# A change to a kernel

A Trainium2 kernel in Tile. Each change is traced through the code before it is run; then its result is given, and at the end why.

## The inputs

From the reference program:

~~~python
D_MODEL = 2048
BATCH = 1
SEQ = 256
DEPTH = 1
CHUNK = 64
N_META = 16
Q_BLOCK = 128
N_BRANCH = 2
BRANCH_WIDTH = D_MODEL // 2
HD_A = 128
H_A = BRANCH_WIDTH // HD_A
KV_A = H_A // 2
ROT_A = HD_A // 4
H_IDX = D_MODEL // 128
D_IDX = 64
ROT_IDX = D_IDX // 4
TOPK_MAX = 256
DK_B = 128
H_B = BRANCH_WIDTH // DK_B
DV_B = BRANCH_WIDTH // H_B
ROPE_THETA = 500000.0
EPS = 1e-6
SPLIT_SIZES = (H_A * HD_A, KV_A * HD_A, KV_A * HD_A, BRANCH_WIDTH,
               H_IDX * D_IDX, D_IDX, H_IDX,
               H_B * DK_B, H_B * DK_B, H_B * DV_B, BRANCH_WIDTH,
               N_BRANCH * D_MODEL)
N_IN = sum(SPLIT_SIZES)
GRID_W = 64
CTX_LEN = 256
D_MIX = D_MODEL
HEAD_DIM = 128
NA_WIDTH = D_MIX // 2
NA_HEADS = NA_WIDTH // HEAD_DIM
NA_KH = 8
NA_KW = 16
FN_WIDTH = D_MIX // 4
FN_GROUPS = 4
FN_GROUP_DIM = FN_WIDTH // FN_GROUPS
HY_WIDTH = D_MIX - NA_WIDTH - FN_WIDTH
HY_ORDER = 2
HY_BANDS = 16
HY_EMB = 1 + 2 * HY_BANDS
HY_FILTER_HIDDEN = 64
HY_FAST_DECAY = 0.3
def setup_inputs(seed=0):
    out = dict(first_inputs(seed))
    for name, value in second_inputs(seed + 1).items():
        if name != "x":
            out[name + "_2"] = value
    return out
def setup_inputs(seed=0):
    import zlib
    import numpy as np
    out = dict(_drawn_inputs(seed))
    spreads = {}
    factors = {'hgrn_lb_logits': 8.0,
     'norm_g': 4.465,
     'q_norm_g': 8.0,
     'k_norm_g': 8.0,
     'idx_k_norm_g': 8.0,
     'hgrn_out_norm_g': 21.387,
     'norm1_g_2': 39.354,
     'norm2_g_2': 38.294,
     'na_rpb_2': 200.0,
     'hy_conv_b_2': 200.0,
     'hy_b1_2': 8.0,
     'hy_b2_2': 8.0,
     'hy_freq_2': 8.0,
     'hy_bias_2': 37.088,
     'mix_norm_g_2': 200.0,
     'ffn_conv_b_2': 54.655,
     'final_norm_g_2': 20.584}
    for name, (base, spread) in spreads.items():
        noise = np.random.default_rng([zlib.crc32(name.encode()), seed]).standard_normal(out[name].shape)
        drawn = base * np.exp(spread * noise) if base else spread * noise
        out[name] = jnp.asarray(drawn.astype(out[name].dtype))
    for name, factor in factors.items():
        out[name] = (out[name] * factor).astype(out[name].dtype)
    return out
~~~

## The kernel

This version passes the check below. Parts that the changes do not touch are left out, as marked.

~~~python
import math
from contextlib import ExitStack
import numpy as np
import concourse.bass as bass
from concourse import mybir
F32 = mybir.dt.float32
F32R = mybir.dt.float32r
I32 = mybir.dt.int32
AF = mybir.ActivationFunctionType
OP = mybir.AluOpType
AX = mybir.AxisListType
PSUM = bass.MemoryType.PSUM
DRAM = bass.MemoryType.DRAM
D = 2048
KT = 16
T = 256
NM = 16
TT = T + NM
EPS = 1e-6
NEG_ADM = -2.0e38
NEG_SEL = -3.0e38
NEG = -3.0e38
RSQRT_MAGIC = float(0x5F3759DF)
HD_SCALE = 128.0 ** -0.5
W_IDX = 16.0 ** -0.5 * 64.0 ** -0.5
TWO_PI = 2.0 * math.pi
# ... lines 27 to 29 left out
RMAGIC = 1.5 * 2.0 ** 23
def _ws(w):
    k, c = w.shape
    return np.ascontiguousarray(w.reshape(k // 128, 128, c // 128, 128).transpose(2, 1, 0, 3))
def _as(w, piece):
    k, c = w.shape
    return np.ascontiguousarray(w.reshape(k // 128, 128, c // piece, piece).transpose(2, 1, 0, 3))
def _pk(v):
    return np.asarray(v).reshape(-1, 128).T
def _rep(v, n):
    return np.broadcast_to(np.asarray(v).reshape(1, -1), (n, v.size))
def _xt(x):
    t, c = x.shape
    return np.ascontiguousarray(x.T.reshape(c // 128, 128, t).transpose(1, 0, 2))
def _rope(rot):
    f = np.float32
    inv = np.power(f(500000.0), -np.arange(0, rot, 2, dtype=f) / f(rot)).astype(f)
    ang = (np.arange(TT, dtype=f)[:, None] * inv[None, :]).astype(f)
    return np.cos(ang.astype(np.float64)).astype(f), np.sin(ang.astype(np.float64)).astype(f)
# ... lines 49 to 99 left out
    lo, hi = math.log(1e-2) / 1.5, math.log(1e-2) / 0.3
# ... lines 101 to 104 left out
_VEC = {}
def _vecs(p):
    off = 0
    cols = []
    for name, a in p:
        a = np.asarray(a)
        _VEC[name] = (off, a.shape[1])
        off += a.shape[1]
        cols.append(a)
    return np.ascontiguousarray(np.concatenate(cols, 1))
def _rpb(r):
    n = r.shape[0]
    out = np.full((n, 128, 2, T), NEG, np.float32)
    col = np.arange(64)
    start = np.clip(col - 8, 0, 48)
    q = np.arange(T)
    qr, qc = q // 64, q % 64
    ok = (qc[None, :] >= start[qc][:, None]) & (qc[None, :] < start[qc][:, None] + 16)
    qi, ki = np.nonzero(ok)
    vals = r[:, qr[ki] - qr[qi] + 7, qc[ki] - qc[qi] + 15]
    out[:, qi % 128, qi // 128, ki] = vals
    return out
# ... lines 127 to 182 left out
NSLOT = 28
RAWB, ARB, HB, LB, T5B, T2B, U2B, PMB = 4, 1, 3, 3, 3, 5, 8, 4
POOL_SHARE = 0.3
class _Prog:
    def __init__(self, ctx, tc, d, taps=()):
        self.tc, self.nc, self.d, self.taps = tc, tc.nc, d, taps
        pool = lambda name, bufs, **kw: ctx.enter_context(tc.tile_pool(name=name, bufs=bufs, **kw))
# ... lines 190 to 208 left out
        self.rate = 0.0
    def name(self, s):
        self.uid += 1
        return f"{s}{self.uid}"
    def slot(self, shape, dt=F32):
        return self.slots.tile(shape, dt, tag="s", name=self.name("s"))
    def chans(self, nb):
        ts = [self.slot([128, 4, T]) for _ in range((nb + 3) // 4)]
        return ts, lambda b: ts[b // 4][:, b % 4]
    def highlow(self, nk, n=T):
        ts = [self.slot([128, 2, 2, n], F32R) for _ in range((nk + 1) // 2)]
        return ts, lambda k: ts[k // 2][:, k % 2]
    def T5(self, n=512, dt=F32, p=128):
        return self.t5.tile([p, n], dt, tag="t5", name=self.name("t5"))
    def T2(self, n=T, dt=F32, p=128):
        return self.t2.tile([p, n], dt, tag="t2", name=self.name("t2"))
    def U2(self, n=T, dt=F32, p=128):
        return self.u2.tile([p, n], dt, tag="u2", name=self.name("u2"))
    def S(self, n, tag, dt=F32, p=128, bufs=None):
        return self.sm.tile([p, n], dt, tag=tag, name=self.name(tag))
    def PM(self):
        return self.pm.tile([128, 512], F32, tag="pm", name=self.name("pm"))
    def PA(self):
        return self.pa.tile([128, 512], F32, tag="pa", name=self.name("pa"))
    def tap(self, name, ap):
        if name in self.taps:
            self.nc.gpsimd.dma_start(self.d["tap_" + name], ap)
    def vec(self, name, j=None, n=1):
        o, c = _VEC[name]
        if j is None:
            return self.vt[:, o:o + c]
        return self.vt[:, o + j:o + j + n]
    def mm(self, out, lhsT, rhs, start, stop):
        self.nc.tensor.matmul(out, lhsT, rhs, start=start, stop=stop, skip_group_check=True)
    def split(self, ap, n):
        nc = self.nc
        raw = self.wraw.tile([128, n], F32, tag="raw", name=self.name("raw"))
        nc.sync.dma_start(raw, ap)
        h = self.wh.tile([128, n], F32R, tag="h", name=self.name("h"))
        l = self.wl.tile([128, n], F32R, tag="l", name=self.name("l"))
# ... lines 249 to 257 left out
    def tick(self):
        if self.bg is None:
            return
        self.credit += self.rate
        while self.credit >= 1.0:
            self.credit -= 1.0
            if next(self.bg, None) is None:
                self.bg = None
                return
    def drain(self, key):
        while key not in self.done:
            next(self.bg)
    def ws(self, w, nkt, x, full=False):
        ps = self.PM()
        k0 = 0
        while k0 < nkt:
            n = min(8, nkt - k0)
            h, l = self.split(w[:, k0:k0 + n, :].rearrange("p a b -> p (a b)"), n * 128)
            for part, wt in ((0, h), (1, l)):
                for j in range(n):
                    k = k0 + j
                    wv = wt[:, j * 128:(j + 1) * 128]
                    xk = x(k)
                    first = part == 0 and k == 0
                    last = part == 1 and k == nkt - 1
                    if full:
                        self.mm(ps[:, :TT], wv, xk[:, 0], first, last)
                        if part == 0:
                            self.mm(ps[:, :TT], wv, xk[:, 1], False, False)
                    elif part == 0:
                        self.mm(ps[:, :].rearrange("p (a b) -> p a b", a=2), wv, xk, first, False)
                    else:
                        self.mm(ps[:, :T], wv, xk[:, 0], False, last)
            k0 += n
        return ps
    def as_(self, w, n, x, meta=None):
        ps = [self.PM() for _ in range(3 if meta is not None else 2)]
        for k0 in range(0, KT, 2):
            h, l = self.split(w[:, k0:k0 + 2, :].rearrange("p a b -> p (a b)"), 2 * n)
            for part, wt in ((0, h), (1, l)):
                for j in range(2):
# ... lines 299 to 301 left out
                    first = part == 0 and k == 0
                    last = part == 1 and k == KT - 1
                    for m in range(2):
                        self.mm(ps[m][:, :n], xk[:, 0, 128 * m:128 * m + 128], wv, first, last)
                        if part == 0:
                            self.mm(ps[m][:, :n], xk[:, 1, 128 * m:128 * m + 128], wv, False, False)
                    if meta is not None:
                        mk = meta[:, k, :]
                        if part == 0:
                            self.mm(ps[2][:48, :n], mk[:, :48], wv, first, False)
                        else:
                            self.mm(ps[2][:NM, :n], mk[:, :NM], wv, False, last)
        return ps
    def meta_out(self, ps, n, out):
        tmp = self.T5(n, p=NM)
        self.nc.scalar.copy(tmp, ps[32:48, :n])
        self.nc.vector.tensor_tensor(out, ps[:NM, :n], tmp, OP.add)
    def half2(self, ps, scale=None):
        tmp = self.T2()
        if scale is None:
            self.nc.scalar.copy(tmp, ps[:, T:])
        else:
            self.nc.scalar.activation(tmp, ps[:, T:], AF.Copy, scale=scale)
        return tmp
    def evac(self, ps, out):
        tmp = self.half2(ps)
        self.nc.vector.tensor_tensor(out, ps[:, :T], tmp, OP.add)
    def put_hl(self, dst, src):
        self.nc.scalar.copy(dst[:, 0], src)
        self.nc.vector.tensor_tensor(dst[:, 1], src, dst[:, 0].bitcast(F32), OP.subtract)
    def rsqrt(self, out, ssum, n, inv, p=128):
        nc = self.nc
        big = n > TT
        mk = (lambda dt=F32: self.T5(n, dt, p)) if big else (
            (lambda dt=F32: self.U2(n, dt, p)) if n > 32 else (lambda dt=F32: self.S(n, "rs", dt, p)))
        v = mk()
        nc.vector.tensor_scalar(v, ssum, inv, EPS, OP.mult, OP.add)
        ii = mk(I32)
        nc.vector.tensor_scalar(ii, v.bitcast(I32), 1, None, OP.arith_shift_right)
        nc.vector.tensor_scalar(out.bitcast(I32), ii, -1.0, RSQRT_MAGIC, OP.mult, OP.add)
        nc.vector.tensor_scalar(v, v, -0.5, None, OP.mult)
        t = mk()
        for _ in range(3):
            nc.vector.tensor_tensor(t, out, out, OP.mult)
            nc.vector.tensor_tensor(t, t, v, OP.mult)
            nc.vector.scalar_tensor_tensor(out, t, 1.5, out, OP.add, OP.mult)
    def transpose(self, out, in_, p=128):
        self.nc.tensor.transpose(out, in_, self.ident[:p, :p])
    def setup(self):
        nc, d = self.nc, self.d
        self.xs = []
        for q in range(4):
            t = self.slot([128, 4, TT])
            nc.sync.dma_start(t, d["xT"][:, 4 * q:4 * q + 4])
            self.xs.append(t)
        nv = d["vec"].shape[1]
        self.vt = self.const.tile([128, nv], F32, name="vt")
        nc.gpsimd.dma_start(self.vt, d["vec"])
        self.ident = self.const.tile([128, 128], F32, name="ident")
        nc.gpsimd.dma_start(self.ident, d["ident"])
        self.ones = self.const.tile([128, 128], F32, name="ones")
        nc.vector.memset(self.ones, 1.0)
        self.misc = self.slot([128, 1008])
        self.rope, self.rows = self.misc[:, 0:144], self.misc[:, 144:464]
        nc.gpsimd.dma_start(self.misc[:, 0:464], d["tabs"])
        self.mod = self.const.tile([128, 96], F32, name="mod")
        self.modc = self.const.tile([128, 32], F32, name="modc")
        m, e0, e1 = (self.const.tile([128, 8], F32, name=f"lb{i}") for i in range(3))
        self.fa = self.const.tile([128, 8], F32, name="fa")
        self.fb = self.const.tile([128, 8], F32, name="fb")
        l0, l1 = self.vec("l0"), self.vec("l1")
        nc.vector.tensor_tensor(m, l0, l1, OP.max)
        nc.vector.tensor_tensor(e0, l0, m, OP.subtract)
        nc.vector.tensor_tensor(e1, l1, m, OP.subtract)
        nc.scalar.activation(e0, e0, AF.Exp)
        nc.scalar.activation(e1, e1, AF.Exp)
# ... lines 378 to 382 left out
        self.cs = self.const.tile([128, 32], F32, name="cs")
        o, _ = _VEC["c"]
        cc = self.vt[:, o:o + 32]
        th = self.const.tile([128, 32], F32, name="csth")
# ... lines 387 to 392 left out
    def ada(self):
        nc, d = self.nc, self.d
        yield 1
        for ch in range(12):
            ctx = ch < 4
            acc = self.aacc.tile([128, 1024], F32, tag="acc", name=self.name("acc"))
            accc = None
            if ctx:
                accc = self.slot([128, 1024])
            for k in range(KT):
                raw = self.araw.tile([128, 1024], F32, tag="ar", name=self.name("ar"))
                nc.sync.dma_start(raw, d["w_ada"][ch, k])
                for a, o in ((acc, 0), (accc, 16)):
                    if a is None:
                        continue
                    c = self.cs[:, o + k:o + k + 1]
                    if k == 0:
                        nc.vector.tensor_scalar(a, raw, c, None, OP.mult)
                    else:
                        nc.vector.scalar_tensor_tensor(a, raw, c, a, OP.mult, OP.add)
                if k == KT - 1:
                    o, _ = _VEC["ada_b"]
                    for a, dst in ((acc, self.mod), (accc, self.modc)):
                        if a is None:
                            continue
                        ps = self.PA()
                        for j in range(8):
                            self.mm(ps[:, j:j + 1], a[:, j * 128:(j + 1) * 128], self.ones[:, 0:1], True, True)
                        nc.vector.tensor_tensor(dst[:, ch * 8:ch * 8 + 8], ps[:, :8],
                                                self.vt[:, o + ch * 8:o + ch * 8 + 8], OP.add)
                    if ch % 2 == 1:
                        self.done.add(ch // 2)
                yield 1
    def chan_rstd(self, views, n, inv, out):
        nc = self.nc
        ps = self.PA()
        for k, v in enumerate(views):
            sq = self.U2(n)
            nc.scalar.activation(sq, v, AF.Square)
            self.mm(ps[:, :n], self.ones, sq, k == 0, k == len(views) - 1)
        self.rsqrt(out, ps[:, :n], n, inv)
    def block1(self):
        nc, d = self.nc, self.d
        rstd = self.T2(TT)
        self.chan_rstd([self.xs[k // 4][:, k % 4] for k in range(KT)], TT, 1.0 / D, rstd)
        meta = self.slot([128, KT, 48], F32R)
        nc.vector.memset(meta.bitcast(F32), 0.0)
        X, xf = self.highlow(KT, TT)
        for k in range(KT):
            hx = self.T2(TT)
            nc.vector.scalar_tensor_tensor(hx, self.xs[k // 4][:, k % 4], self.vec("norm_g", k), rstd, OP.mult, OP.mult)
            self.put_hl(xf(k), hx)
            if k % 2 == 1:
                t = X[k // 2]
                nc.vector.tensor_copy(meta[:, k - 1:k + 1, 0:NM], t[:, :, 0, 0:NM].bitcast(F32))
                nc.vector.tensor_copy(meta[:, k - 1:k + 1, 32:48], t[:, :, 1, 0:NM].bitcast(F32))
        xr = lambda k: xf(k)[:, :, NM:TT]
        self.rate = 0.42
        qi = [self.slot([128, 1024]) for _ in range(2)]
        kw = [self.S(80, "kw") for _ in range(2)]
        kim = self.S(80, "kim", p=NM)
        for pc in range(3):
            ps = self.as_(d["w_qi"][pc], 368, xr, meta if pc == 2 else None)
            for m in range(2):
                e = min(1024, (pc + 1) * 368)
                nc.scalar.copy(qi[m][:, pc * 368:e], ps[m][:, :e - pc * 368])
                if pc == 2:
                    nc.scalar.copy(kw[m], ps[m][:, 288:368])
            if pc == 2:
                tmp = self.T2(80, p=NM)
                nc.scalar.copy(tmp, ps[2][32:48, 288:368])
                nc.vector.tensor_tensor(kim, ps[2][:NM, 288:368], tmp, OP.add)
# ... lines 465 to 468 left out
        ps = self.as_(d["w_ka"][0], 512, xr, meta)
        for m in range(2):
            nc.scalar.copy(ka[m], ps[m])
        self.meta_out(ps[2], 512, kam)
        kaT = self.slot([128, 4, TT])
        for m, t, p, c0, tab in ((0, ka[0], 128, NM, 0), (1, ka[1], 128, NM + 128, 1), (2, kam, NM, 0, 2)):
            self.head_norm(t, p, 4, 128, self.rows[:p, 128:256])
            self.rope_tok(t, p, 4, 128, 16, tab, 0)
            tp = self.PA()
            for h in range(4):
                self.transpose(tp[:, h * 128:h * 128 + p], t[:, h * 128:(h + 1) * 128], p)
# ... lines 480 to 486 left out
        for m in range(2):
            self.head_norm(qa[m], 128, 8, 128, self.rows[:, 0:128])
            self.rope_tok(qa[m], 128, 8, 128, 16, m, 0)
            for g in range(2):
                tp = self.PA()
                for h in range(4):
                    hh = 4 * g + h
# ... lines 494 to 498 left out
        ps = self.as_(d["w_va"][0], 512, xr, meta)
# ... lines 500 to 504 left out
        fm = self.const.tile([128, 8, NM], F32, name="fm")
        km = self.const.tile([128, 8, NM], F32, name="km")
        kr, krv = self.chans(8)
        for b in range(8):
            ps = self.ws(d["w_fb"][b], KT, xf, full=True)
            th = self.T2(TT)
            nc.scalar.activation(th, ps[:, :TT], AF.Tanh, scale=0.5)
            nc.vector.tensor_scalar(fm[:, b], th[:, :NM], self.fb[:, b:b + 1], self.fa[:, b:b + 1], OP.mult, OP.add)
            nc.vector.tensor_scalar(frv(b), th[:, NM:], self.fb[:, b:b + 1], self.fa[:, b:b + 1], OP.mult, OP.add)
            nc.vector.tensor_scalar(krv(b), frv(b), -1.0, 1.0, OP.mult, OP.add)
        nc.vector.tensor_scalar(km, fm, -1.0, 1.0, OP.mult, OP.add)
        qb, qbv = self.chans(8)
        for b in range(8):
            ps = self.ws(d["w_qb"][b], KT, xr)
            z = self.T2()
            self.evac(ps, z)
            th = self.T2()
            nc.scalar.activation(th, z, AF.Tanh, scale=0.5)
            nc.vector.tensor_scalar(th, th, 0.5, 0.5, OP.mult, OP.add)
# ... lines 524 to 526 left out
        for pc in range(2):
# ... lines 528 to 530 left out
            self.meta_out(ps[2], 512, vbm[:, pc * 512:(pc + 1) * 512])
        ob = self.hgrn(qb, kr, fr, km, fm, vb, vbm)
        y = []
        for br, (wn, o) in enumerate((("w_za", oT), ("w_zb", ob))):
            _, yv = self.highlow(8)
            y.append(yv)
            for b in range(8):
                ps = self.ws(d[wn][b], KT, xr)
                z = self.T2()
                self.evac(ps, z)
                th = self.T2()
                nc.scalar.activation(th, z, AF.Tanh, scale=0.5)
                nc.vector.tensor_scalar(th, th, 0.5, 0.5, OP.mult, OP.add)
                u = self.T2()
                nc.vector.tensor_tensor(u, z, th, OP.mult)
                yy = self.T2()
                nc.vector.tensor_tensor(yy, o(b), u, OP.mult)
                self.put_hl(yv(b), yy)
        LEAD = 3
        gates = {}
        def gate(n):
            gt = self.gp.tile([128, 2, T], F32, tag="g", name=self.name("g"))
            for br in range(2):
                ps = self.ws(d["w_gt"][16 * br + n], KT, xr)
                z = self.T2()
                self.evac(ps, z)
                g = gt[:, br]
                nc.scalar.activation(g, z, AF.Tanh, scale=0.5)
                nc.gpsimd.tensor_scalar(g, g, 0.5, 0.5, OP.mult, OP.add)
                gates[n, br] = g
        for n in range(LEAD):
            gate(n)
        _, M = self.highlow(16)
# ... lines 564 to 575 left out
        self.xd = self.dr.tile([128, KT, T], F32, name="x1d")
# ... lines 577 to 602 left out
    def rope_tok(self, t, p, nh, hd, half, tab, off):
# ... lines 604 to 614 left out
        nc.vector.tensor_tensor(ts[3], x1, si, OP.mult)
        nc.vector.tensor_tensor(x1, ts[0], ts[1], OP.subtract)
        nc.vector.tensor_tensor(x2, ts[2], ts[3], OP.add)
    def indexer(self, qi, kw, kim):
# ... lines 619 to 621 left out
        for m, t, p, c0 in ((0, kw[0], 128, NM), (1, kw[1], 128, NM + 128), (2, kim, NM, 0)):
            kk = self.U2(128, p=p)
            nc.vector.tensor_copy(kk[:, :64], t[:p, 0:64])
            self.head_norm(kk, p, 1, 64, self.rows[:p, 256:320])
            self.rope_tok(kk, p, 1, 64, 8, m, 96)
            nc.vector.tensor_copy(kk[:, 64:], kk[:, :64])
            tp = self.PA()
            self.transpose(tp[:, :p], kk, p)
            nc.scalar.copy(kiT[:, c0:c0 + p], tp[:, :p])
        wi = self.const.tile([128, 2, 16], F32, name="wi")
        for m in range(2):
            self.rope_tok(qi[m], 128, 16, 64, 8, m, 96)
            nc.vector.tensor_scalar(wi[:, m], kw[m][:, 64:80], W_IDX, None, OP.mult)
            for g in range(2):
                tp = self.PA()
                for h in range(4):
                    hh = 4 * g + h
# ... lines 639 to 642 left out
        self.score0 = self.const.tile([128, NM + 128], F32, name="score0")
        for m in range(2):
            w = NM + 128 * (m + 1)
            acc = self.score0 if m == 0 else self.misc[:, 736:1008]
            for h in range(16):
                ps = self.PA()
                b = 64 * (h % 2)
                self.mm(ps[:, :w], qit(h // 2)[b:b + 64, 128 * m:128 * m + 128], kiT[b:b + 64, :w], True, True)
                r = self.U2(w)
                nc.scalar.activation(r, ps[:, :w], AF.Relu)
                if h == 0:
                    nc.vector.tensor_scalar(acc, r, wi[:, m, 0:1], None, OP.mult)
                else:
                    nc.vector.scalar_tensor_tensor(acc, r, wi[:, m, h:h + 1], acc, OP.mult, OP.add)
            nc.vector.memset(acc[0:64, w - 64:w], NEG_ADM)
# ... lines 658 to 664 left out
    def dsa(self, qat, kaT, va, vam):
        nc = self.nc
        _, oT = self.chans(8)
        for h in range(8):
            g = h // 2
            pt = self.PA()
            ptm = self.PA()
            for m in range(2):
                w = NM + 128 * (m + 1)
                ps = self.PA()
                self.mm(ps[:, :w], qat(h)[:, 128 * m:128 * m + 128], kaT[:, g, :w], True, True)
                t = self.U2(w)
                nc.vector.scalar_tensor_tensor(t, ps[:, :w], HD_SCALE, self.sel[m], OP.mult, OP.add)
                mx = self.S(1, "mx")
                nc.vector.tensor_reduce(mx, t, AX.X, OP.max, negate=True)
                sm = self.S(1, "sum")
                p = self.U2(w)
                nc.scalar.activation(p, t, AF.Exp, bias=mx, accum_out=sm)
                r = self.S(1, "rec")
                nc.vector.reciprocal(r, sm)
# ... lines 685 to 690 left out
            nc.scalar.copy(pT, pt[:, :384])
            pTm = self.U2(T, p=NM)
            nc.vector.tensor_copy(pTm, ptm[:NM, :T])
            po = self.PA()
            gs = slice(g * 128, g * 128 + 128)
            self.mm(po[:, :T], va[:, 0, gs], pT[:, :T], True, False)
            self.mm(po[:, :T], vam[:, gs], pTm, False, False)
            self.mm(po[:, 128:T], va[:, 1, gs], pT[:, 256:384], False, True)
            nc.scalar.copy(oT(h), po[:, :T])
        return oT
    def hgrn(self, qbs, krs, frs, km, fm, vb, vbm):
        nc = self.nc
        hm = self.slot([128, 8, 128])
        nc.gpsimd.dma_start(hm, self.d["hmask"])
        flat = lambda t: t.rearrange("p h t -> p (h t)")
        mt = self.const.tile([128, 2, 64], F32, name="mt")
        cur = flat(fm)
        for lv in range(4):
            n = 1 << lv
            nb = 128 // (2 * n)
            k3 = flat(km).rearrange("p (b n) -> p b n", n=2 * n)
            c3 = cur.rearrange("p (b two) -> p b two", two=2)
            nc.vector.tensor_tensor(k3[:, :, :n], k3[:, :, :n], c3[:, :, 1:2].to_broadcast([128, nb, n]), OP.mult)
            if lv < 3:
                nxt = mt[:, lv % 2, :nb]
                nc.vector.tensor_tensor(nxt, c3[:, :, 0], c3[:, :, 1], OP.mult)
                cur = nxt
        a1t = self.slot([128, 2, 512])
        for g in range(2):
            qb, kr, fr = qbs[g], krs[g], frs[g]
            a0 = self.slot([128, 4, T])
            a1 = a1t[:, g].rearrange("p (h t) -> p h t", h=4)
            def scores(level):
                for b in range(2):
                    ps = self.PA()
                    sl = slice(128 * b, 128 * b + 128)
                    for j in range(4):
                        self.mm(ps[:, 128 * j:128 * j + 128], kr[:, j, sl], qb[:, j, sl], True, True)
                    dst = a0[:, :, 0:128] if b == 0 else a1
                    src = ps.rearrange("p (h t) -> p h t", h=4)
                    mk = hm[:, level].unsqueeze(1).to_broadcast([128, 4, 128])
                    if level == 0:
                        nc.vector.tensor_tensor(dst, src, mk, OP.mult)
                    else:
                        nc.vector.copy_predicated(dst, mk.bitcast(I32), src)
            scores(0)
            nc.vector.tensor_tensor(flat(qb), flat(qb), flat(fr), OP.mult)
            for lv in range(7):
                n = 1 << lv
                scores(lv + 1)
                nb = 1024 // (2 * n)
                q3 = flat(qb).rearrange("p (b n) -> p b n", n=2 * n)
                k3 = flat(kr).rearrange("p (b n) -> p b n", n=2 * n)
                f3 = flat(fr).rearrange("p (b n) -> p b n", n=2 * n)
                lo, hi = f3[:, :, 0:1], f3[:, :, n:n + 1]
                nc.vector.tensor_tensor(q3[:, :, n:], q3[:, :, n:], lo.to_broadcast([128, nb, n]), OP.mult)
                nc.vector.tensor_tensor(k3[:, :, :n], k3[:, :, :n], hi.to_broadcast([128, nb, n]), OP.mult)
                nc.vector.tensor_tensor(lo, lo, hi, OP.mult)
            ps = self.PA()
            for j in range(4):
                self.mm(ps[:, 128 * j:128 * j + 128], kr[:, j, 0:128], qb[:, j, 128:], True, True)
            nc.scalar.copy(a0[:, :, 128:], ps.rearrange("p (h t) -> p h t", h=4))
            nc.vector.tensor_tensor(qb[:, :, 128:], qb[:, :, 128:], fr[:, :, 0:1].to_broadcast([128, 4, 128]), OP.mult)
            pss = self.PA()
            for j in range(4):
                h = 4 * g + j
                pm = self.PA()
                self.mm(pm[:NM, :T], km[:, h], qb[:, j], True, True)
                am = self.U2(T, p=NM)
                nc.scalar.copy(am, pm[:NM, :T])
                hs = slice(h * 128, h * 128 + 128)
                po = self.PA()
                self.mm(po[:, :T], vb[0][:, hs], a0[:, j], True, False)
                self.mm(po[:, :T], vbm[:, hs], am, False, False)
                self.mm(po[:, 128:T], vb[1][:, hs], a1[:, j], False, True)
                nc.vector.tensor_copy(qb[:, j], po[:, :T])
                sq = self.U2()
                nc.scalar.activation(sq, po[:, :T], AF.Square)
                self.mm(pss[32 * j:32 * j + 32, :T], self.ones[:, :32], sq, True, True)
            rs = self.U2()
            self.rsqrt(rs, pss[:, :T], T, 1.0 / 128)
            for j in range(4):
                pb = self.PA()
                self.mm(pb[:, :T], self.ones[32 * j:32 * j + 1, :], rs[32 * j:32 * j + 1, :], True, True)
                nc.vector.scalar_tensor_tensor(qb[:, j], qb[:, j], self.vec("hg", 0), pb[:, :T], OP.mult, OP.mult)
        return lambda h: qbs[h // 4][:, h % 4]
    def modulated(self, views, g, sh, sc, n=T):
        nc = self.nc
        rstd = self.U2()
        self.chan_rstd(views, n, 1.0 / D, rstd)
        a = self.S(16, "moda")
        nc.vector.scalar_tensor_tensor(a, sc, 1.0, g, OP.add, OP.mult)
        _, out = self.highlow(KT)
        for k in range(KT):
            h = self.U2()
            nc.vector.scalar_tensor_tensor(h, views[k], a[:, k:k + 1], rstd, OP.mult, OP.mult)
            h2 = self.U2()
            nc.scalar.activation(h2, h, AF.Identity, bias=sh[:, k:k + 1])
            self.put_hl(out(k), h2)
        return out
    def ctx_kv(self):
        nc, d = self.nc, self.d
        cx, cv = self.chans(16)
        for q in range(4):
            nc.gpsimd.dma_start(cx[q], d["ctxT"][:, 4 * q:4 * q + 4])
        xc = self.modulated([cv(k) for k in range(16)], self.vec("n1"), self.modc[:, 0:16], self.modc[:, 16:32])
        _, self.kc = self.chans(8)
        for b in range(8):
            self.evac(self.ws(d["w_k2"][b], KT, xc), self.kc(b))
        self.vc = [self.slot([128, 1024]) for _ in range(2)]
        for pc in range(2):
            ps = self.as_(d["w_v2"][pc], 512, xc)
            for m in range(2):
                nc.scalar.copy(self.vc[m][:, pc * 512:(pc + 1) * 512], ps[m])
    def sin_reduced(self, out, arg):
        nc = self.nc
        n = self.U2(T, p=64)
        nc.vector.tensor_scalar(n, arg, 1.0 / TWO_PI, RMAGIC, OP.mult, OP.add)
        nc.vector.tensor_scalar(n, n, RMAGIC, None, OP.subtract)
        for c in (C1, C2, C3):
            nc.vector.scalar_tensor_tensor(arg, n, -c, arg, OP.mult, OP.add)
        pi = float(np.float32(3.1415925))
        nc.vector.tensor_scalar(arg, arg, pi, -pi, OP.min, OP.max)
        nc.scalar.activation(out, arg, AF.Sin)
    def hyena_filter(self):
        nc, d = self.nc, self.d
        hs = self.const.tile([64, 3], F32, name="hs")
        nc.gpsimd.dma_start(hs, d["hsm"])
        w12 = self.const.tile([64, 128], F32, name="w12")
        nc.gpsimd.dma_start(w12[:33, :64], d["hw1"])
        nc.gpsimd.dma_start(w12[:, 64:], d["hw2"])
        zt = self.U2(T, p=33)
        nc.gpsimd.dma_start(zt, d["zT"])
        win = self.slot([128, 2, 512])
# ... lines 825 to 831 left out
        for layer in range(2):
            ps = self.PA()
            wl = w12[:33, :64] if layer == 0 else w12[:, 64:]
            self.mm(ps[:64, :T], wl, cur, True, True)
            arg = self.U2(T, p=64)
            nc.vector.tensor_scalar(arg, ps[:64, :T], hs[:, layer:layer + 1], hs[:, 2:3], OP.add, OP.mult)
            nx = self.U2(T, p=64)
            self.sin_reduced(nx, arg)
            cur = nx
        self.spec = []
        for o in range(2):
# ... lines 843 to 845 left out
            A = self.slot([128, 2, 512])
            B = self.slot([128, 2, 512])
            for m in range(2):
                hw = []
                for dr in range(2):
                    ps = self.PA()
                    c0 = dr * 512
                    self.mm(ps, cur[:, 128 * m:128 * m + 128], w3[:, c0:c0 + 512], True, True)
                    t = self.T5()
                    nc.vector.tensor_tensor(t, ps, win[:, m], OP.mult)
# ... lines 856 to 858 left out
                nc.vector.tensor_tensor(A[:, m], hw[0], hw[1], OP.add)
                nc.vector.tensor_tensor(B[:, m], hw[0], hw[1], OP.subtract)
            for f in range(2):
                for ri, src in ((0, A), (1, B)):
                    ps = self.PA()
                    for m in range(2):
                        self.mm(ps, self.dft[ri][:, m, 128 * f:128 * f + 128], src[:, m], m == 0, m == 1)
                    nc.scalar.copy(sp[ri][:, f], ps)
            ps = self.PA()
            for m in range(2):
                self.mm(ps[0:1, :], self.dft[1][:, m, 0:1], A[:, m], m == 0, m == 1)
            nc.vector.tensor_copy(sp[1][0:1, 0], ps[0:1, :])
            self.spec.append(sp)
    def long_conv(self, z, o, done):
        nc = self.nc
        zt = self.slot([128, 2, 512])
        for m in range(2):
            tp = self.PA()
            for b in range(4):
                self.transpose(tp[:, b * 128:b * 128 + 128], z[:, b, 128 * m:128 * m + 128])
            nc.scalar.copy(zt[:, m], tp)
        Y = [self.slot([128, 2, 512]) for _ in range(2)]
        sp = self.spec[o]
        for f in range(2):
            pz = []
            for ri in range(2):
                ps = self.PA()
                for m in range(2):
                    self.mm(ps, self.dft[ri][:, m, 128 * f:128 * f + 128], zt[:, m], m == 0, m == 1)
                pz.append(ps)
            t0, t1 = self.T5(), self.T5()
            nc.vector.tensor_tensor(t0, pz[0], sp[0][:, f], OP.mult)
            nc.vector.tensor_tensor(t1, pz[1], sp[1][:, f], OP.mult)
            nc.vector.tensor_tensor(Y[0][:, f], t0, t1, OP.subtract)
            t2, t3 = self.T5(), self.T5()
            nc.vector.tensor_tensor(t2, pz[0], sp[1][:, f], OP.mult)
            nc.vector.tensor_tensor(t3, pz[1], sp[0][:, f], OP.mult)
            nc.vector.tensor_tensor(Y[1][:, f], t2, t3, OP.add)
            if f == 0:
                nc.vector.tensor_copy(Y[0][0:1, 0], t0[0:1, :])
                nc.vector.tensor_copy(Y[1][0:1, 0], t1[0:1, :])
        for b in range(4):
            ps = self.PA()
            i = 0
            for ri in range(2):
                for f in range(2):
                    self.mm(ps[:, :T], Y[ri][:, f, b * 128:b * 128 + 128], self.dft[2 + ri][:, f], i == 0, i == 3)
                    i += 1
            done(b, ps)
    def dwconv(self, src, out, w, b, n, j):
        nc = self.nc
        wc = lambda t: self.vec(w, t * n + j)
        nc.scalar.activation(out, src, AF.Identity, scale=wc(1), bias=self.vec(b, j))
        nc.vector.scalar_tensor_tensor(out[:, 1:], src[:, :T - 1], wc(0), out[:, 1:], OP.mult, OP.add)
        nc.vector.scalar_tensor_tensor(out[:, :T - 1], src[:, 1:], wc(2), out[:, :T - 1], OP.mult, OP.add)
    def merge(self, views, n, o, out):
        rstd = self.U2()
        self.chan_rstd(views, T, 1.0 / (128 * n), rstd)
        for k, v in enumerate(views):
            t = self.U2()
            self.nc.vector.scalar_tensor_tensor(t, v, self.vec("mg", o + k), rstd, OP.mult, OP.mult)
            self.put_hl(out(o + k), t)
    def block2(self):
        nc, d = self.nc, self.d
        xh = self.modulated([self.x1(k) for k in range(16)], self.vec("n1"), self.mod[:, 0:16], self.mod[:, 16:32])
        self.ctx_kv()
        v2 = [self.slot([128, 1024]) for _ in range(2)]
        for pc in range(2):
            ps = self.as_(d["w_v2"][pc], 512, xh)
            for m in range(2):
                nc.scalar.copy(v2[m][:, pc * 512:(pc + 1) * 512], ps[m])
        aot, ao = self.chans(8)
        for h in range(8):
            kk = self.T5()
            self.evac(self.ws(d["w_k2"][h], KT, xh), kk[:, :T])
            nc.vector.tensor_copy(kk[:, T:], self.kc(h))
            ps = self.ws(d["w_q2"][h], KT, xh)
            tmp = self.half2(ps, HD_SCALE)
            qq = self.U2()
            nc.vector.scalar_tensor_tensor(qq, ps[:, :T], HD_SCALE, tmp, OP.mult, OP.add)
            bias = self.T5()
            nc.gpsimd.dma_start(bias, d["rpb"][h].rearrange("p m s -> p (m s)"))
            pT = self.slot([128, 4, T])
            for m in range(2):
                ps = self.PA()
                self.mm(ps, qq[:, 128 * m:128 * m + 128], kk, True, True)
                t = self.T5()
                nc.vector.tensor_tensor(t[:, :T], ps[:, :T], bias[:, m * T:(m + 1) * T], OP.add)
                nc.scalar.copy(t[:, T:], ps[:, T:])
                mx = self.S(1, "mx")
                nc.vector.tensor_reduce(mx, t, AX.X, OP.max, negate=True)
                sm = self.S(1, "sum")
                nc.scalar.activation(t, t, AF.Exp, bias=mx, accum_out=sm)
                r = self.S(1, "rec")
                nc.vector.reciprocal(r, sm)
                nc.vector.tensor_scalar(t, t, r, None, OP.mult)
                tp = self.PA()
                for b in range(4):
                    self.transpose(tp[:, b * 128:b * 128 + 128], t[:, b * 128:b * 128 + 128])
                nc.scalar.copy(pT[:, :, 128 * m:128 * m + 128], tp.rearrange("p (b t) -> p b t", b=4))
            po = self.PA()
            hs = slice(h * 128, h * 128 + 128)
            for b in range(4):
                vv = v2 if b < 2 else self.vc
                self.mm(po[:, :T], vv[b % 2][:, hs], pT[:, b], b == 0, b == 3)
            nc.vector.tensor_copy(ao(h), po[:, :T])
        self.hyena_filter()
        fi = self.slot([128, 4, T])
# ... lines 967 to 971 left out
        for g in range(4):
            self.evac(self.ws(d["w_f2"][g], KT, xh), fi[:, g])
            gt = self.T5()
            ps = self.PA()
            for m in range(2):
                self.mm(ps[:, m * 256:(m + 1) * 256], fi[:, g, 128 * m:128 * m + 128], fd, True, True)
            nc.scalar.copy(gt, ps)
            po = self.PA()
            i = 0
            for cs in range(2):
                for m in range(2):
                    self.mm(po[:, :T], gt[:, m * 256 + cs * 128:m * 256 + cs * 128 + 128], fl[:, cs, m], i == 0, i == 3)
                    i += 1
            nc.scalar.copy(fo[:, g], po[:, :T])
        self.tap("fo", fo)
        us = [self.slot([128, 4, T]) for _ in range(3)]
        for b in range(12):
            src = self.T2()
            self.evac(self.ws(d["w_h2"][b], KT, xh), src)
            self.dwconv(src, us[b // 4][:, b % 4], "hcw", "hcb", 12, b)
        _, yv = self.highlow(KT)
        self.merge([ao(h) for h in range(8)], 8, 0, yv)
        self.merge([fo[:, g] for g in range(4)], 4, 8, yv)
        z1 = self.slot([128, 4, T])
        hy = self.slot([128, 4, T])
        def gate(src, mul, dst, o):
            def done(b, ps):
                t = self.U2()
                nc.vector.scalar_tensor_tensor(t, src[:, b], self.vec("hb", 4 * o + b), ps[:, :T], OP.mult, OP.add)
                nc.vector.tensor_tensor(dst[:, b], t, mul[:, b], OP.mult)
            return done
        self.long_conv(us[0], 0, gate(us[0], us[1], z1, 0))
        self.long_conv(z1, 1, gate(z1, us[2], hy, 1))
        self.tap("hy", hy)
        self.merge([hy[:, g] for g in range(4)], 4, 12, yv)
        self.drain(4)
        self.rate = 0.12
        x2t, x2 = self.chans(16)
        x2d = self.dr.tile([128, KT, T], F32, name="x2d")
        for n in range(16):
            ps = self.ws(d["w_o2"][n], KT, yv)
            xk = self.T2()
            nc.gpsimd.dma_start(xk, self.xd[:, n])
            g1 = self.mod[:, 32 + n:33 + n]
            tmp = self.half2(ps, g1)
            xx = x2(n)
            nc.vector.scalar_tensor_tensor(xx, ps[:, :T], g1, xk, OP.mult, OP.add)
            nc.vector.tensor_tensor(xx, xx, tmp, OP.add)
            nc.gpsimd.dma_start(x2d[:, n], xx)
        for q in range(4):
            self.tap(f"x2_{q}", x2t[q])
        xh2 = self.modulated([x2(k) for k in range(16)], self.vec("n2"), self.mod[:, 48:64], self.mod[:, 64:80])
        _, midv = self.highlow(40)
        midx = [self.gp.tile([128, 2, T], F32R, tag="g", name=self.name("g")) for _ in range(4)]
        mid = lambda k: midv(k) if k < 40 else midx[k - 40]
        for j in range(44):
            src = self.T2()
            self.evac(self.ws(d["w_ug"][j], KT, xh2), src)
            gt = self.T2()
            self.dwconv(src, gt, "fcw", "fcb", 44, j)
            nc.scalar.activation(gt, gt, AF.Gelu_apprx_tanh)
            ps = self.ws(d["w_uu"][j], KT, xh2)
            u = self.T2()
            self.evac(ps, u)
            nc.vector.tensor_tensor(u, u, gt, OP.mult)
            self.put_hl(mid(j), u)
        x3t, x3 = self.chans(16)
        for n in range(16):
            ps = self.ws(d["w_dn"][n], 44, mid)
            xk = self.T2()
            nc.gpsimd.dma_start(xk, x2d[:, n])
            g2 = self.mod[:, 80 + n:81 + n]
            tmp = self.half2(ps, g2)
            xx = x3(n)
            nc.vector.scalar_tensor_tensor(xx, ps[:, :T], g2, xk, OP.mult, OP.add)
            nc.vector.tensor_tensor(xx, xx, tmp, OP.add)
        rstd = self.T2()
        self.chan_rstd([x3(k) for k in range(16)], T, 1.0 / D, rstd)
        for k in range(16):
            v = x3(k)
            nc.vector.scalar_tensor_tensor(v, v, self.vec("fg", k), rstd, OP.mult, OP.mult)
            if k % 4 == 3:
                q = k - 3
                nc.sync.dma_start(d["out"][:, q:q + 4], x3t[k // 4])
def _build(tc, d, taps=()):
    with ExitStack() as ctx:
        p = _Prog(ctx, tc, d, taps)
        p.setup()
        p.block1()
        p.drain(1)
        p.block2()
def kernel(**inputs):
    import concourse.bacc as _bacc
    import concourse.tile as _tile
    from concourse.bass_utils import run_bass_kernel_spmd as _run
    arrays = _prep(inputs)
    nc = _bacc.Bacc("TRN2", target_bir_lowering=False, num_devices=1)
    d = {}
    for name, a in arrays.items():
        d[name] = nc.dram_tensor(f"in_{name}", a.shape, mybir.dt.from_np(a.dtype), kind="ExternalInput").ap()
    d["out"] = nc.dram_tensor("out_0_dram", (128, KT, T), F32, kind="ExternalOutput").ap()
# ... lines 1073 to 1078 left out
~~~

## The check

Each version is built for the chip and then run in the instruction-level simulator with its race detector on. The run must end, and the outputs must be finite and agree with the reference within bounds. A version can fail by a data race, a semaphore race, a deadlock, NaN or inf, wrong values, a read of memory that it has not written, or a refusal by the build. The simulator fills memory that was never written with NaN and refuses most reads of bytes that still belong to an earlier tile. Tile gives a tile its slot at its first write; tiles of one tag take their slots in the order in which the code first writes them, while other ready work may be reordered; a deadlock over slots is found when the kernel is built.

## Change 1, to the kernel above

~~~diff
--- before.py
+++ after.py
@@ -411,6 +411,7 @@
                     else:
                         nc.vector.scalar_tensor_tensor(a, raw, c, a, OP.mult, OP.add)
                 if k == KT - 1:
+                    yield 1
                     o, _ = _VEC["ada_b"]
                     for a, dst in ((acc, self.mod), (accc, self.modc)):
                         if a is None:
@@ -423,18 +424,30 @@
                     if ch % 2 == 1:
                         self.done.add(ch // 2)
                 yield 1
-    def chan_rstd(self, views, n, inv, out):
-        nc = self.nc
+    def chan_rstd(self, views, n, inv):
+        nc = self.nc
+        starts = list(range(0, n - 127, 128)) + ([n - 128] if n % 128 else [])
+        nt = len(starts)
         ps = self.PA()
         for k, v in enumerate(views):
             sq = self.U2(n)
             nc.scalar.activation(sq, v, AF.Square)
-            self.mm(ps[:, :n], self.ones, sq, k == 0, k == len(views) - 1)
-        self.rsqrt(out, ps[:, :n], n, inv)
+            for m, t0 in enumerate(starts):
+                self.mm(ps[:, m:m + 1], sq[:, t0:t0 + 128], self.ones[:, 0:1], k == 0 and m == 0, k == len(views) - 1)
+        r = self.S(nt, "cr")
+        self.rsqrt(r, ps[:, :nt], nt, inv)
+        dg = self.U2(n)
+        out = self.PA()
+        for m, t0 in enumerate(starts):
+            lo = 128 * m - t0
+            w = min(128, n - 128 * m)
+            dm = dg[:, 128 * m:128 * m + w]
+            nc.vector.tensor_scalar(dm, self.ident[:, lo:lo + w], r[:, m:m + 1], None, OP.mult)
+            self.mm(out[:, 128 * m:128 * m + w], self.ones, dm, True, True)
+        return out[:, :n]
     def block1(self):
         nc, d = self.nc, self.d
-        rstd = self.T2(TT)
-        self.chan_rstd([self.xs[k // 4][:, k % 4] for k in range(KT)], TT, 1.0 / D, rstd)
+        rstd = self.chan_rstd([self.xs[k // 4][:, k % 4] for k in range(KT)], TT, 1.0 / D)
         meta = self.slot([128, KT, 48], F32R)
         nc.vector.memset(meta.bitcast(F32), 0.0)
         X, xf = self.highlow(KT, TT)
@@ -724,15 +737,20 @@
                 for b in range(2):
                     ps = self.PA()
                     sl = slice(128 * b, 128 * b + 128)
+                    dst = a0[:, :, 0:128] if b == 0 else a1
+                    if level == 0:
+                        for j in range(4):
+                            self.mm(ps[:, 128 * j:128 * j + 128], kr[:, j, sl], qb[:, j, sl], True, True)
+                        src = ps.rearrange("p (h t) -> p h t", h=4)
+                        mk = hm[:, 0].unsqueeze(1).to_broadcast([128, 4, 128])
+                        nc.vector.tensor_tensor(dst, src, mk, OP.mult)
+                        continue
+                    n = 1 << (level - 1)
+                    odd = lambda v: v.rearrange("p (c n) -> p c n", n=2 * n)[:, :, n:]
                     for j in range(4):
-                        self.mm(ps[:, 128 * j:128 * j + 128], kr[:, j, sl], qb[:, j, sl], True, True)
-                    dst = a0[:, :, 0:128] if b == 0 else a1
-                    src = ps.rearrange("p (h t) -> p h t", h=4)
-                    mk = hm[:, level].unsqueeze(1).to_broadcast([128, 4, 128])
-                    if level == 0:
-                        nc.vector.tensor_tensor(dst, src, mk, OP.mult)
-                    else:
-                        nc.vector.copy_predicated(dst, mk.bitcast(I32), src)
+                        po = ps[:, 64 * j:64 * j + 64].rearrange("p (c n) -> p c n", n=n)
+                        self.mm(po, kr[:, j, sl], odd(qb[:, j, sl]), True, True)
+                        nc.vector.copy_predicated(odd(dst[:, j]), odd(hm[:, level]).bitcast(I32), po)
             scores(0)
             nc.vector.tensor_tensor(flat(qb), flat(qb), flat(fr), OP.mult)
             for lv in range(7):
@@ -776,17 +794,16 @@
         return lambda h: qbs[h // 4][:, h % 4]
     def modulated(self, views, g, sh, sc, n=T):
         nc = self.nc
-        rstd = self.U2()
-        self.chan_rstd(views, n, 1.0 / D, rstd)
+        rstd = self.chan_rstd(views, n, 1.0 / D)
         a = self.S(16, "moda")
         nc.vector.scalar_tensor_tensor(a, sc, 1.0, g, OP.add, OP.mult)
         _, out = self.highlow(KT)
         for k in range(KT):
             h = self.U2()
             nc.vector.scalar_tensor_tensor(h, views[k], a[:, k:k + 1], rstd, OP.mult, OP.mult)
-            h2 = self.U2()
-            nc.scalar.activation(h2, h, AF.Identity, bias=sh[:, k:k + 1])
-            self.put_hl(out(k), h2)
+            o = out(k)
+            nc.scalar.activation(o[:, 0], h, AF.Identity, bias=sh[:, k:k + 1])
+            nc.vector.scalar_tensor_tensor(o[:, 1], h, sh[:, k:k + 1], o[:, 0].bitcast(F32), OP.add, OP.subtract)
         return out
     def ctx_kv(self):
         nc, d = self.nc, self.d
@@ -912,8 +929,7 @@
         nc.vector.scalar_tensor_tensor(out[:, 1:], src[:, :T - 1], wc(0), out[:, 1:], OP.mult, OP.add)
         nc.vector.scalar_tensor_tensor(out[:, :T - 1], src[:, 1:], wc(2), out[:, :T - 1], OP.mult, OP.add)
     def merge(self, views, n, o, out):
-        rstd = self.U2()
-        self.chan_rstd(views, T, 1.0 / (128 * n), rstd)
+        rstd = self.chan_rstd(views, T, 1.0 / (128 * n))
         for k, v in enumerate(views):
             t = self.U2()
             self.nc.vector.scalar_tensor_tensor(t, v, self.vec("mg", o + k), rstd, OP.mult, OP.mult)
@@ -1005,7 +1021,7 @@
         self.tap("hy", hy)
         self.merge([hy[:, g] for g in range(4)], 4, 12, yv)
         self.drain(4)
-        self.rate = 0.12
+        self.rate = 0.25
         x2t, x2 = self.chans(16)
         x2d = self.dr.tile([128, KT, T], F32, name="x2d")
         for n in range(16):
@@ -1035,6 +1051,7 @@
             self.evac(ps, u)
             nc.vector.tensor_tensor(u, u, gt, OP.mult)
             self.put_hl(mid(j), u)
+        self.drain(5)
         x3t, x3 = self.chans(16)
         for n in range(16):
             ps = self.ws(d["w_dn"][n], 44, mid)
@@ -1045,8 +1062,7 @@
             xx = x3(n)
             nc.vector.scalar_tensor_tensor(xx, ps[:, :T], g2, xk, OP.mult, OP.add)
             nc.vector.tensor_tensor(xx, xx, tmp, OP.add)
-        rstd = self.T2()
-        self.chan_rstd([x3(k) for k in range(16)], T, 1.0 / D, rstd)
+        rstd = self.chan_rstd([x3(k) for k in range(16)], T, 1.0 / D)
         for k in range(16):
             v = x3(k)
             nc.vector.scalar_tensor_tensor(v, v, self.vec("fg", k), rstd, OP.mult, OP.mult)
~~~

### Trace

1. Hunks in order.
- `ada`: an extra `yield 1` at `k == KT - 1`, before the matmuls; touches the life of `acc`, `accc` and the tick count.
- `chan_rstd`: sums go to [token, 1] columns of a PA bank; new tag "cr" in `sm`; `dg` in U2; result returned as a PA tile.
- `block1`, `modulated`, `merge`, final norm: `rstd` is now PSUM, with no T2/U2 tile.
- `hgrn.scores`: for level ≥ 1 only odd half-blocks are computed, 64 columns per head, with a copy per head.
- `modulated`: high part by activation, low part by one vector instruction.
- `block2`: rate 0.25 and `drain(5)`.

2. The yield in `ada`. A chunk now takes 17 yields. The locals `acc`, `accc`, `ch`, `k` survive in the generator, and `o` is rebound after the yield. `accc` keeps a slot one tick longer. Could that push slot demand over `NSLOT = 28`? One `accc` was already live through nearly all of the first four chunks, so only the end of the last one moves: 64 yields become 68. At rate 0.42 that is about ten splits, and the gate loop's `M` slots are then only beginning to be written. The exact total cannot be formed, because parts of `block1` and `split` are left out. No visible allocation takes a slot that only a later `ada` step would free.

3. `chan_rstd` with n = 272: `range(0, 145, 128)` gives 0 and 128, and 272 % 128 = 16 adds 144. So `starts` = [0, 128, 144] and nt = 3. For n = 256 it is [0, 128] with nt = 2. The slice `sq[:, 144:272]` ends exactly at the tile's end.

4. Accumulation: three columns share one bank. Does a start flag destroy a neighbour? Start is `k == 0 and m == 0`, so only the first matmul clears bits. M = 128, so it clears all four quadrants of the bank. At k = 0 the matmuls for m = 1 and 2 find clear bits on their columns and overwrite. From k = 1 to 15 every column finds its bit set and adds. This is the first of the two idioms the Trainium skill gives on the PSUM page for groups sharing a bank: start only on the first matmul, disjoint columns. Stop has no effect on the data. The three groups therefore sum all 16 views.

5. `self.rsqrt(r, ps[:, :nt], nt, inv)`: n = 3, so `mk` takes `self.S(n, "rs", ...)`. `v`, `ii`, `t` are first written in that order; `ii` is dead after `out` is written and before `t` begins. The `sm` pool's count is in the left-out `__init__`, so no failure can be drawn from it. `r` is fully written over [128, 3] before `r[:, m:m + 1]` is read. `v` reads PSUM as its only tensor input, which VectorE may do.

6. Diagonal broadcast. m = 0: lo = 0, w = 128. m = 1: lo = 0, w = 128. m = 2: lo = 256 − 144 = 112, w = 16. `self.ident[:, 112:128]` has its column i nonzero at partition 112 + i, which in r's column 2 is token 144 + 112 + i = 256 + i. It lands in `dg[:, 256 + i]`, the right token. `ones` as stationary sums over partitions, so every partition of `out[:, t]` holds rstd of token t. Columns 0 to 271 are all covered. `dg` is written in each slice before its matmul. Each matmul starts, clearing bits, yet data remains and nothing accumulates afterwards, so earlier columns hold. `ident` comes from the DMA in `setup`, and Tile orders that read.

7. PSUM `rstd` as operand: `scalar_tensor_tensor(hx, xs, vec, rstd, ...)` has one SBUF tensor, one pointer scalar and one PSUM tensor. The PSUM page of the Trainium skill allows one PSUM tensor input on VectorE; the limit is met in `block1`, `modulated`, `merge` and the final norm, as every view there is SBUF. Does a PA tile held through these loops starve another PA request? None of the loops calls `split` or `PA`, so nothing between `out`'s first write and its last read requests a bank. `chan_rstd` needs two PA tiles together at most, while `dsa` already holds `pt`, `ptm` and `ps`.

8. `scores`, level 1: n = 1; `odd` views 128 columns as [64, 2] and keeps index 1, giving [128, 64, 1]. `po` is 64 columns as [128, 64, 1]. Level 4: n = 8, `odd` gives [128, 8, 8], `po` [128, 8, 8]. Level 7: n = 64, both [128, 1, 64]. Shapes agree for output, mask, data and the matmul's moving operand. Heads occupy columns 0–63 up to 192–255 of the bank.

9. Does skipping the even halves drop wanted scores? `scores(lv + 1)` is called with `n = 1 << lv` in the outer loop, and inside n = 1 << (level − 1), the same number. The recurrence right after scales `q3[:, :, n:]` and `k3[:, :, :n]`: queries in the second half, keys in the first. A level's pairs therefore have their query in the odd half, exactly the kept columns. The mask itself is made in a left-out part; that recurrence requires it to be zero on even columns, since same-half pairs belong to smaller levels. Even columns keep what level 0 and the other levels put there.

10. Reads of old bytes: level 0 writes all of `a0[:, :, 0:128]` and `a1` through `tensor_tensor(dst, src, mk)`, so predicated copies land on written data. The matmul fills all 64 columns that `po` names. Bits cleared by the next head's start do not alter data.

11. Bank conflict: PE writes head 1 while VectorE copies head 0 of the same bank? The Trainium skill says such a pair at the same time raises a collision. Both are accesses of one tile `ps`, and Tile serializes two engines on one bank within a tensor, so matmul j = 1 waits for copy j = 0. Likewise `flat(qb)` is scaled only after the matmuls have read it, by tracked dependence. This costs time, not correctness.

12. `modulated`: `o[:, 0]` receives the rounded h + sh. Then `(h + sh) − o[:, 0]` goes to `o[:, 1]`. The operand order of `scalar_tensor_tensor` is (in0 op0 scalar) op1 in1, as `nc.vector.scalar_tensor_tensor(out, t, 1.5, out, OP.add, OP.mult)` shows, so the sign is right. All tensors are SBUF, and the scalar is [128, 1]. The pair equals what `put_hl` produced.

13. `drain(5)`: if the generator has ended, key 5 was added before its last yield, so the loop is not entered. Otherwise it runs on to chunk 11. `mod[:, 80:96]`, chunks 10 and 11, is thus written before `g2` is read. The faster rate moves work earlier only. During this stage `ada` uses no slot, as `ctx` is false.

14. Weighing: the riskiest new access is the shared-bank accumulation in `chan_rstd`, closed by `k == 0 and m == 0` over disjoint columns. The next is the odd-half copy, closed by the matching n in the recurrence. No fault followed from the printed lines; some pool counts, such as that of `sm`, remain unseen. The forecast is that the version passes.

Verdict before the run: it passes the check (chance of passing: 88 in 100).

### Result

The version passed the check.

## Why change 1 passed

A near version read memory that it had not written, or went out of bounds:

~~~text
RuntimeError: Attempt to read data for sbuf tensor mod_115 (id: 14) accessed memory that's uninitialized
~~~

From that version to this one:

~~~diff
--- before.py
+++ after.py
@@ -434,5 +434,5 @@
             nc.scalar.activation(sq, v, AF.Square)
             for m, t0 in enumerate(starts):
-                self.mm(ps[:, m:m + 1], sq[:, t0:t0 + 128], self.ones[:, 0:1], k == 0, k == len(views) - 1)
+                self.mm(ps[:, m:m + 1], sq[:, t0:t0 + 128], self.ones[:, 0:1], k == 0 and m == 0, k == len(views) - 1)
         r = self.S(nt, "cr")
         self.rsqrt(r, ps[:, :nt], nt, inv)
@@ -1022,5 +1022,5 @@
         self.merge([hy[:, g] for g in range(4)], 4, 12, yv)
         self.drain(4)
-        self.rate = 0.12
+        self.rate = 0.25
         x2t, x2 = self.chans(16)
         x2d = self.dr.tile([128, KT, T], F32, name="x2d")
@@ -1052,4 +1052,5 @@
             nc.vector.tensor_tensor(u, u, gt, OP.mult)
             self.put_hl(mid(j), u)
+        self.drain(5)
         x3t, x3 = self.chans(16)
         for n in range(16):
~~~

The easiest place to break was the background generator `ada`, which must write `mod[:, 80:96]` (chunks 10 and 11) before `g2` reads it. The added `yield 1` makes a chunk 17 steps, so after `drain(4)` chunks 10 and 11 need 34 steps, against 32 before.

The near version kept `self.rate = 0.12` and had no `drain(5)`. Taking one tick per `split` (the call is in left-out lines) and no work done ahead, `w_o2` gives 32 splits, `w_ug` and `w_uu` 176, and `w_dn` up to n = 8 another 54: 262 × 0.12 = 31.44 steps. Carried credit is below 1, so 34 is not reached when `g2` takes column 88. The message names `mod`; column 88 is the likely place.

A read traced before any instruction that writes its bytes has no producer for Tile to wait on. That follows from the code's order and the message.

Here `self.drain(5)` makes sure that key 5 has been added, after both chunks' `mod` writes and before the `w_dn` loop. At rate 0.25 the 208 earlier splits alone give 52 steps, so by the same count the drain finds the key already there.

The old start flag would let the matmuls for m = 1 and 2 clear the bits of earlier columns at k = 0, so that k = 1 overwrites those columns and view 0 is lost there; its effect was not run separately.

On a chip. No chip run of this version is shown, and a pass in the simulator leaves that open.

The trace in hindsight. The forecast was right. Step 13 decided it: `drain(5)` precedes the read of `mod[:, 80:96]`. It did not count why the drain was needed: 34 steps against 31.44 at the old rate. Step 4 rightly closed the start flag.

Step 12 is false in its proof: "as ... shows, so the sign is right". The quoted call ends in `OP.mult`, which is commutative, so it cannot show the order of a subtraction; the pass agrees with that order, but a wrong sign in the small low part might also stay within the bounds, which are not printed.

Step 2 rested on a guess about `M` slots, step 5 on the unseen `sm` count, step 9 on the left-out mask. The pass settles these for the simulator.

To carry over. When a yield is added to a background generator paced by credits, recount steps against ticks up to every read of its results, and where the ticks may fall short find a drain for the key of that read, or a later key, before it.
